# A change to a kernel

A Trainium2 kernel in Tile. Each change is traced through the code before it is run; then its result is given, and at the end why.

## The inputs

From the reference program:

~~~python
D_MODEL = 2048
BATCH = 1
SEQ = 256
DEPTH = 2
N_META = 16
N_MIXERS = 2
N_SC_LAYERS = (DEPTH + 1) // 2
N_GDN_LAYERS = DEPTH // 2
SC_WIDTH = 3
GDN_NK = 16
GDN_NV = 32
GDN_DK = 128
GDN_DV = 128
GDN_QK_DIM = GDN_NK * GDN_DK
GDN_V_DIM = GDN_NV * GDN_DV
GDN_CONV_DIM = 2 * GDN_QK_DIM + GDN_V_DIM
GDN_PROJ_DIM = GDN_CONV_DIM + GDN_V_DIM + 2 * GDN_NV
GDN_CONV_WIDTH = 4
CHUNK = 64
D_FF = ((math.ceil(8 * D_MODEL / 3) + 255) // 256) * 256
NORM_EPS = 1e-6
L2_EPS = 1e-6
kernel_name = "hybrid_shortconv_gdn_meta"
_drawn_inputs = setup_inputs
def setup_inputs(seed: int = 0) -> dict:
    key = jax.random.key(seed)
    ks = jax.random.split(key, 20)
    f32 = jnp.float32
    def nrm(k, shape, fan_in):
        return jax.random.normal(k, shape, f32) * (fan_in ** -0.5)
    def gain(k, shape):
        return 1.0 + 0.02 * jax.random.normal(k, shape, f32)
    return {
        "x": jax.random.normal(ks[0], (BATCH, SEQ, D_MODEL), f32),
        "meta_tokens": jax.random.normal(ks[1], (N_META, D_MODEL), f32),
        "mixer_norm": gain(ks[2], (DEPTH, D_MODEL)),
        "ffn_norm": gain(ks[3], (DEPTH, D_MODEL)),
        "sc_w_in": nrm(ks[4], (N_SC_LAYERS, D_MODEL, 3 * D_MODEL), D_MODEL),
        "sc_conv_w": nrm(ks[5], (N_SC_LAYERS, SC_WIDTH, D_MODEL), SC_WIDTH),
        "sc_w_out": nrm(ks[6], (N_SC_LAYERS, D_MODEL, D_MODEL), D_MODEL),
        "gdn_w_in": nrm(ks[7], (N_GDN_LAYERS, D_MODEL, GDN_PROJ_DIM), D_MODEL),
        "gdn_conv_w": nrm(ks[8], (N_GDN_LAYERS, GDN_CONV_WIDTH, GDN_CONV_DIM), GDN_CONV_WIDTH),
        "gdn_a_log": jnp.log(jax.random.uniform(ks[9], (N_GDN_LAYERS, GDN_NV), f32, 1.0, 16.0)),
        "gdn_dt_bias": 1.0 + 0.1 * jax.random.normal(ks[10], (N_GDN_LAYERS, GDN_NV), f32),
        "gdn_norm_w": gain(ks[11], (N_GDN_LAYERS, GDN_DV)),
        "gdn_w_out": nrm(ks[12], (N_GDN_LAYERS, GDN_V_DIM, D_MODEL), GDN_V_DIM),
        "ffn_w_gate": nrm(ks[13], (DEPTH, D_MODEL, D_FF), D_MODEL),
        "ffn_w_up": nrm(ks[14], (DEPTH, D_MODEL, D_FF), D_MODEL),
        "ffn_w_down": nrm(ks[15], (DEPTH, D_FF, D_MODEL), D_FF),
        "final_norm": gain(ks[16], (D_MODEL,)),
    }
def setup_inputs(seed=0):
    import zlib
    import numpy as np
    out = dict(_drawn_inputs(seed))
    spreads = {}
    factors = {'ffn_norm': 3.412,
     'gdn_dt_bias': 64.0,
     'gdn_norm_w': 40.046,
     'final_norm': 8.417,
     'gdn_a_log': 8.0}
    for name, (base, spread) in spreads.items():
        noise = np.random.default_rng([zlib.crc32(name.encode()), seed]).standard_normal(out[name].shape)
        drawn = base * np.exp(spread * noise) if base else spread * noise
        out[name] = __import__('jax').numpy.asarray(drawn.astype(out[name].dtype))
    for name, factor in factors.items():
        out[name] = (out[name] * factor).astype(out[name].dtype)
    return out
~~~

## The kernel

This version passes the check below. Parts that the changes do not touch are left out, as marked.

~~~python
from contextlib import ExitStack
import concourse.bass as bass
import concourse.tile as tile
from concourse import mybir
from concourse._compat import with_exitstack
F32 = mybir.dt.float32
F32R = mybir.dt.float32r
I32 = mybir.dt.int32
AF = mybir.ActivationFunctionType
ALU = mybir.AluOpType
AX = mybir.AxisListType
PSUM = bass.MemoryType.PSUM
DRAM = bass.MemoryType.DRAM
P = 128
NEG = -3.0e38
EPS = 1e-6
AO = 32
class Dims:
    def __init__(self, D=2048, DFF=5632, NK=16, SEQ=256, META=16, C=68, FS=4, HS=8, PIECE=8, ZE=32, VA=(18, 6, 6, 2), YX=3, VB=8, RATE=1.6):
        self.D, self.DFF, self.NK, self.SEQ, self.META, self.C = D, DFF, NK, SEQ, META, C
        self.FS, self.HS, self.PIECE, self.ZE, self.VA, self.YX, self.VB, self.RATE = FS, HS, PIECE, ZE, VA, YX, VB, RATE
        self.T = SEQ + META
        self.KT = D // P
        self.NF = DFF // P
        self.NV = 2 * NK
        self.N = self.T // C
        self.FT = self.NF // FS
        self.NST = self.NV // HS
        kt = self.KT
        o = 0
        self.off = {}
        for name, w in (("norm", 5 * kt), ("scc", 3 * kt), ("gcc", 4 * (2 * self.NK + self.NV)),
                        ("gnw", 1), ("alog", 1), ("dtb", 1)):
            self.off[name] = o
            o += w
        self.NPAR = o
    def gdn_order(self):
        ze = self.ZE
        seq = [("ba", 0)] + [("k", j) for j in range(self.NK)] + [("z", j) for j in range(ze)]
        seq += [("q", j) for j in range(self.NK)]
        v = [("v", j) for j in range(self.NV)]
        z = [("z", j) for j in range(ze, self.NV)]
        for s in range(self.NST):
            seq += v[:self.VA[s]]
            v = v[self.VA[s]:]
            n = len(z) if s == self.NST - 1 else 0
            seq += z[:n]
            z = z[n:]
            seq += [("o", s * self.KT + j) for j in range(self.KT)]
        return seq
class Stream:
    def __init__(self, nc, tc, ctx, piece_cols, raw_bufs, part_bufs):
        self.nc = nc
        self.raw = ctx.enter_context(tc.tile_pool(name="wraw", bufs=raw_bufs))
        self.par = ctx.enter_context(tc.tile_pool(name="wpar", bufs=part_bufs))
        self.cols = piece_cols
        self.RB, self.SA = raw_bufs, part_bufs - 1
        self.src = []
        self.raws, self.parts = {}, {}
        self.nd = self.ns = self.nu = 0
    def add(self, ap, cols):
        self.src.append((ap, cols))
    def dma(self):
        ap, cols = self.src[self.nd]
        t = self.raw.tile([P, self.cols], F32, tag="raw", name=f"raw{self.nd}")
        self.nc.sync.dma_start(out=t[:, :cols], in_=ap)
        self.raws[self.nd] = t
        self.nd += 1
    def split(self):
        i = self.ns
        cols = self.src[i][1]
        t = self.raws.pop(i)
        hi = self.par.tile([P, self.cols], F32R, tag="whi", name=f"whi{i}")
        lo = self.par.tile([P, self.cols], F32R, tag="wlo", name=f"wlo{i}")
        self.nc.scalar.copy(out=hi[:, :cols], in_=t[:, :cols])
        self.nc.vector.tensor_tensor(out=lo[:, :cols], in0=t[:, :cols],
                                     in1=hi[:, :cols].bitcast(F32), op=ALU.subtract)
        self.parts[i] = (hi, lo)
        self.ns += 1
    def ahead(self):
        n = len(self.src)
        while self.ns < min(n, self.nu + self.SA + 1):
            while self.nd < min(n, self.ns + self.RB):
                self.dma()
            self.split()
    def take(self):
        self.ahead()
        r = self.parts.pop(self.nu)
        self.nu += 1
        return r
class Clockwork:
    def __init__(self):
        self.t = 0
        self.due = []
        self.sides = []
    def later(self, n, fn):
        self.due.append((self.t + n, fn))
    def side(self, gen, rate):
        self.sides.append([gen, rate, 0.0])
    def tick(self):
        self.t += 1
        now = [f for t, f in self.due if t <= self.t]
        self.due = [(t, f) for t, f in self.due if t > self.t]
        for f in now:
            f()
        for s in list(self.sides):
            self.step(s, s[1])
    def step(self, s, budget):
        s[2] += budget
        while s[2] > 0:
            try:
                s[2] -= next(s[0])
            except StopIteration:
                self.sides.remove(s)
                return
    def flush(self):
        while self.due:
            self.t += 1
            now = [f for t, f in self.due if t <= self.t]
            self.due = [(t, f) for t, f in self.due if t > self.t]
            for f in now:
                f()
    def drain(self, until, why=""):
        t = self.t
        while not until():
            assert self.sides or self.due
            self.tick()
        if self.t > t:
            print("drained", self.t - t, why, "at", t)
@with_exitstack
def trunk(ctx: ExitStack, tc: tile.TileContext, d: Dims, xT, par, w_sc, w_sco, w_q, w_k, w_v, w_z, w_ba,
          w_go, w_gu, w_dn, outT):
    nc = tc.nc
    T, KT, NK, NV, C, N, HS = d.T, d.KT, d.NK, d.NV, d.C, d.N, d.HS
    M0, S = d.META, d.SEQ
    NI = NV * N
    CC = C * C
    PK = min(d.PIECE, KT)
    G4 = min(4, NK, KT)
    ck = Clockwork()
    cp = ctx.enter_context(tc.tile_pool(name="const", bufs=1))
    dp = ctx.enter_context(tc.tile_pool(name="scratch", bufs=1, space=DRAM))
    pm = ctx.enter_context(tc.tile_pool(name="pm", bufs=4, space=PSUM))
    st = Stream(nc, tc, ctx, PK * P, 4, 4)
    tp = ctx.enter_context(tc.tile_pool(name="tmp", bufs=2))
    def psum(w):
        return pm.tile([P, 512], F32, tag="mm", name="mm")[:, :w]
    def pieces(nk):
        npc = -(-nk // PK)
        base, ext = divmod(nk, npc)
        return [base + (1 if i < ext else 0) for i in range(npc)]
    def add_unit(ap, nk):
        k0 = 0
        for n in pieces(nk):
            st.add(ap[:, k0 * P:(k0 + n) * P], n * P)
            k0 += n
    def ffn_order(L):
        seq = [("g", 0)]
        for s in range(d.FS):
            if s + 1 < d.FS:
                seq.append(("g", s + 1))
            seq.append(("d", s))
        for kind, s in seq:
            if kind == "g":
                for f in range(s * d.FT, (s + 1) * d.FT):
                    add_unit(w_gu[L, 0, f], KT)
                    add_unit(w_gu[L, 1, f], KT)
            else:
                for j in range(KT):
                    add_unit(w_dn[L, s, j], d.FT)
        return seq
    for j in range(KT):
        for g in range(3):
# ... lines 174 to 176 left out
    seq0 = ffn_order(0)
    gseq = d.gdn_order()
    for kind, j in gseq:
        if kind == "o":
            add_unit(w_go[j // KT, j % KT], HS)
        else:
            add_unit({"ba": [w_ba], "k": w_k, "q": w_q, "z": w_z, "v": w_v}[kind][j], KT)
    seq1 = ffn_order(1)
    def gemm(ps, xs, nk, a, b):
        k = 0
        for n in pieces(nk):
            hi, lo = st.take()
            for i in range(n):
                xh, xl = xs[k]
                wh, wl = hi[:, i * P:(i + 1) * P], lo[:, i * P:(i + 1) * P]
                nc.tensor.matmul(ps, wh, xh[:, a:b], start=(k == 0), stop=False)
                nc.tensor.matmul(ps, wh, xl[:, a:b], start=False, stop=False)
                nc.tensor.matmul(ps, wl, xh[:, a:b], start=False, stop=(k == nk - 1))
# ... lines 195 to 199 left out
    hq = [cp.tile([P, G4, T], F32, name=f"h{g}") for g in range(KT // G4)]
    h = [hq[k // G4][:, k % G4] for k in range(KT)]
    xs = [(cp.tile([P, T], F32R, name=f"xh{k}"), cp.tile([P, T], F32R, name=f"xl{k}")) for k in range(KT)]
    prm = cp.tile([P, d.NPAR], F32, name="prm")
    ones = cp.tile([P, P], F32, name="ones")
    nc.gpsimd.memset(ones, 1.0)
    ident = cp.tile([P, P], F32, name="ident")
    nc.gpsimd.affine_select(out=ident, in_=ones, pattern=[[-1, P]], compare_op=ALU.is_equal, fill=0.0,
                            base=0, channel_multiplier=1)
    nident = cp.tile([P, P], F32, name="nident")
    nc.gpsimd.tensor_scalar(out=nident, in0=ident, scalar1=-1.0, scalar2=None, op0=ALU.mult)
    Rt = cp.tile([P, T], F32, name="Rt")
    R2 = cp.tile([P, T], F32, name="R2")
    def pcol(name, i):
        o = d.off[name] + i
        return prm[:, o:o + 1]
    def rsqrt(pool, out, v, np_, w, tag):
        y = pool.tile([np_, w], F32, tag=tag + "y", name=tag + "y", bufs=1)
        t = pool.tile([np_, w], F32, tag=tag + "t", name=tag + "t", bufs=1)
        nc.vector.tensor_scalar(out=t.bitcast(I32), in0=v.bitcast(I32), scalar1=1, scalar2=None,
                                op0=ALU.logical_shift_right)
        nc.vector.tensor_scalar(out=y.bitcast(I32), in0=t.bitcast(I32), scalar1=-1, scalar2=0x5F3759DF,
                                op0=ALU.mult, op1=ALU.add)
        for it in range(3):
            nc.vector.tensor_tensor(out=t, in0=y, in1=y, op=ALU.mult)
            nc.vector.scalar_tensor_tensor(out=t, in0=v, scalar=-0.5, in1=t, op0=ALU.mult, op1=ALU.mult)
            nc.vector.scalar_tensor_tensor(out=(out if it == 2 else y), in0=t, scalar=1.5, in1=y,
                                           op0=ALU.add, op1=ALU.mult)
    class Norm:
        def __init__(self, idx, a):
            self.idx, self.a, self.n = idx, a, 0
            self.acc = tp.tile([P, T], F32, tag="nacc", name="nacc", bufs=1)
        def split(self, k):
            a = self.a
            hk = h[k][:, a:T]
            xh, xl = xs[k][0][:, a:T], xs[k][1][:, a:T]
            w = pcol("norm", self.idx * KT + k)
            nc.scalar.activation(out=xh, in_=hk, func=AF.Copy, scale=w)
            nc.vector.scalar_tensor_tensor(out=xl, in0=hk, scalar=w, in1=xh.bitcast(F32),
                                           op0=ALU.mult, op1=ALU.subtract)
        def square(self, k):
            a = self.a
            hk = h[k][:, a:T]
            if self.n == 0:
                nc.scalar.activation(out=self.acc[:, a:T], in_=hk, func=AF.Square)
            else:
                sq = tp.tile([P, T], F32, tag="nsq", name="nsq")
                nc.scalar.activation(out=sq[:, a:T], in_=hk, func=AF.Square)
                nc.gpsimd.tensor_tensor(out=self.acc[:, a:T], in0=self.acc[:, a:T], in1=sq[:, a:T], op=ALU.add)
            self.n += 1
        def finish(self):
            a = self.a
            ps = psum(T)
            nc.tensor.matmul(ps[:, a:T], ones, self.acc[:, a:T], start=True, stop=True)
            v = tp.tile([P, T], F32, tag="nv", name="nv", bufs=1)
            nc.vector.tensor_scalar(out=v[:, a:T], in0=ps[:, a:T], scalar1=1.0 / d.D, scalar2=EPS,
                                    op0=ALU.mult, op1=ALU.add)
            rsqrt(tp, Rt[:, a:T], v[:, a:T], P, T - a, "n")
    def split2(pool, x, w, tag, bufs):
        hi = pool.tile([P, w], F32R, tag=tag + "h", name=tag + "h", bufs=bufs)
        lo = pool.tile([P, w], F32R, tag=tag + "l", name=tag + "l", bufs=bufs)
        nc.scalar.copy(out=hi, in_=x)
        nc.vector.tensor_tensor(out=lo, in0=x, in1=hi.bitcast(F32), op=ALU.subtract)
        return hi, lo
    nm = Norm(0, 0)
    nc.scalar.dma_start(out=prm, in_=par)
    for g in range(KT // G4):
        nc.sync.dma_start(out=hq[g], in_=xT[:, g * G4 * T:(g + 1) * G4 * T])
        if st.nd < st.RB:
            st.dma()
    for g in range(KT // G4):
        for k in range(g * G4, (g + 1) * G4):
            nm.split(k)
        if st.ns < st.nd and st.ns <= st.SA:
            st.split()
    def norm0():
        for k in range(KT):
            nm.square(k)
        ck.later(2, norm1)
    def norm1():
        nm.finish()
        nc.vector.tensor_tensor(out=R2, in0=Rt, in1=Rt, op=ALU.mult)
    ck.later(1, norm0)
    with tc.tile_pool(name="scy", bufs=1) as yp, tc.tile_pool(name="sct", bufs=2) as sp:
        ys = [None] * KT
        def sc_post(j, pb, pc, pu):
            cw = [pcol("scc", 3 * j + i) for i in range(3)]
            c2 = sp.tile([P, T], F32, tag="c2", name="c2")
            nc.vector.tensor_tensor(out=c2, in0=pc, in1=R2, op=ALU.mult)
            cu = sp.tile([P, T], F32, tag="cu", name="cu")
            nc.vector.tensor_tensor(out=cu, in0=pu, in1=c2, op=ALU.mult)
            cv = sp.tile([P, T], F32, tag="cv", name="cv")
            nc.scalar.activation(out=cv, in_=cu, func=AF.Copy, scale=cw[2])
            b1 = sp.tile([P, T], F32, tag="b1", name="b1")
# ... lines 294 to 297 left out
            y = sp.tile([P, T], F32, tag="y", name="y")
# ... lines 299 to 310 left out
        def resid(nrm, ps, j, a, mode):
            nc.vector.tensor_tensor(out=h[j][:, a:T], in0=ps, in1=h[j][:, a:T], op=ALU.add)
            if mode:
                if mode == 1:
                    nrm.split(j)
                nrm.square(j)
                if mode == 2:
                    nc.scalar.activation(out=h[j][:, a:T], in_=h[j][:, a:T], func=AF.Copy,
                                         scale=pcol("norm", nrm.idx * KT + j))
                if j == KT - 1:
                    if mode == 1:
                        ck.later(2, nrm.finish)
                    else:
                        nrm.finish()
        for j in range(KT):
            ps = psum(T)
            gemm(ps, ys, KT, 0, T)
            resid(nm, ps, j, 0, 1)
            ck.tick()
    def ffn(seq, a, nxt, last):
        W = T - a
        with tc.tile_pool(name="act", bufs=2 * d.FT) as ap_, tc.tile_pool(name="ft", bufs=2) as fp:
            acts = {}
            def up(s, g1, pu):
                u1 = fp.tile([P, W], F32, tag="u1", name="u1")
                nc.vector.tensor_tensor(out=u1, in0=pu, in1=Rt[:, a:T], op=ALU.mult)
                nc.gpsimd.tensor_tensor(out=u1, in0=u1, in1=g1, op=ALU.mult)
                ck.later(1, lambda: acts[s].append(split2(ap_, u1, W, "a", 2 * d.FT)))
            for kind, s in seq:
                if kind == "g":
                    acts[s] = []
                    for f in range(d.FT):
                        pg, pu = psum(W), psum(W)
                        gemm(pg, xs, KT, a, T)
                        ck.tick()
                        g1 = fp.tile([P, W], F32, tag="g1", name="g1")
                        nc.vector.tensor_tensor(out=g1, in0=pg, in1=Rt[:, a:T], op=ALU.mult)
                        nc.scalar.activation(out=g1, in_=g1, func=AF.Silu)
                        gemm(pu, xs, KT, a, T)
                        up(s, g1, pu)
                        ck.tick()
                else:
                    fin = s == d.FS - 1
                    nm = Norm(nxt, a) if fin else None
                    ck.flush()
                    for j in range(KT):
                        ps = psum(W)
                        gemm(ps, acts[s], d.FT, 0, W)
                        resid(nm, ps, j, a, (2 if last else 1) if fin else 0)
                        ck.tick()
                    del acts[s]
    ffn(seq0, 0, 2, False)
    def dram(name, shape):
        return dp.tile(shape, F32, name=name)
    Gd, Bd, Ed, Ld = dram("Gd", [NV, T]), dram("Bd", [NV, T]), dram("Ed", [NV, T]), dram("Ld", [NV, N])
    Kd, Qd = dram("Kd", [NK, P, T]), dram("Qd", [NK, P, T])
    rkd, rqd = dram("rkd", [NK, T]), dram("rqd", [NK, T])
    KKd = dram("KKd", [NK * N, CC])
    Dd, Ud = dram("Dd", [NI, CC]), dram("Ud", [NI, CC])
    Zd = dram("Zd", [NV, P, S])
    gctx = ExitStack()
    gp = gctx.enter_context(tc.tile_pool(name="gdnc", bufs=1))
    ngb = gp.tile([C, NI], F32, name="btok")
    glb = gp.tile([P, NI], F32, name="glb")
    pc_ = gctx.enter_context(tc.tile_pool(name="pc", bufs=2, space=PSUM))
    pd_ = gctx.enter_context(tc.tile_pool(name="pd", bufs=2, space=PSUM))
    zp = gctx.enter_context(tc.tile_pool(name="zp", bufs=2))
    def psc():
        return pc_.tile([P, 512], F32, tag="c", name="psc")
    def psd():
        return pd_.tile([P, 512], F32, tag="d", name="psd")
    def conv_in(ps, pool, ci):
        x1 = pool.tile([P, T], F32, tag="cx", name="cx")
        nc.vector.tensor_tensor(out=x1, in0=ps, in1=Rt, op=ALU.mult)
        cv = pool.tile([P, T], F32, tag="cc", name="cc")
        nc.scalar.activation(out=cv, in_=x1, func=AF.Copy, scale=pcol("gcc", 4 * ci + 3))
        for i in (1, 2, 3):
            nc.vector.scalar_tensor_tensor(out=cv[:, i:T], in0=x1[:, 0:T - i], scalar=pcol("gcc", 4 * ci + 3 - i),
                                           in1=cv[:, i:T], op0=ALU.mult, op1=ALU.add)
        return cv
    pha = ExitStack()
    ka = pha.enter_context(tc.tile_pool(name="pha", bufs=1))
    kt_ = pha.enter_context(tc.tile_pool(name="phat", bufs=2))
    A = slice(AO, AO + NV)
    Bi = ka.tile([NI, C], F32, name="Bi")
    Gi = ka.tile([NI, C], F32, name="Gi")
    def half(name, w=T):
        return ka.tile([AO + NV, w], F32, name=name)[A]
    def gates(ps):
        ba = ka.tile([AO + NV, T], F32, name="ba")
        nc.vector.tensor_tensor(out=ba, in0=ps[:AO + NV], in1=Rt[:AO + NV], op=ALU.mult)
        bb = ba[:NV]
        nc.scalar.activation(out=bb, in_=bb, func=AF.Exp, scale=-1.0)
        o = d.off["alog"]
# ... lines 405 to 443 left out
        Dw = ka.tile([NI, C, C], F32, tag="W", name="Dw")
# ... lines 445 to 448 left out
        for _ in range(16):
            yield 1.0
        pt = psc()
# ... lines 452 to 455 left out
        nc.gpsimd.dma_start(out=Dd, in_=Dw.rearrange("i s c -> i (s c)"))
        state["gdone"] = True
    onehot = ka.tile([P, 2 * NK - 1], F32, name="onehot")
    nc.gpsimd.memset(onehot, 0.0)
    nc.gpsimd.memset(onehot[:, NK - 1:NK], 1.0)
    state = {}
    def qk_post(kind, j, ps):
        if j == 0:
            state[kind] = (psd(), [])
        pss, raws = state[kind]
        cv = conv_in(ps, kt_, (NK if kind == "k" else 0) + j)
        if j % G4 == 0:
            if kind == "q":
                ck.drain(lambda: state.get("kdone", 0) > j // G4)
            raws.append(ka.tile([P, G4, T], F32, tag=f"raw{j // G4}", name=f"{kind}{j}"))
        kr = raws[-1][:, j % G4]
        sq = kt_.tile([P, T], F32, tag="sq", name="sq")
        nc.scalar.activation(out=kr, in_=cv, func=AF.Silu)
        nc.scalar.activation(out=sq, in_=kr, func=AF.Square)
        def ss():
            nc.tensor.matmul(pss[:NK, :T], onehot[:, NK - 1 - j:2 * NK - 1 - j], sq, start=(j == 0),
                             stop=(j == NK - 1))
            if j == NK - 1:
                ck.side(qk_norm(kind, pss, raws), 1.0)
        ck.later(6, ss)
    def qk_norm(kind, pss, raws):
        rd, Od = (rkd, Kd) if kind == "k" else (rqd, Qd)
        v = kt_.tile([NK, T], F32, tag="qv", name="qv", bufs=1)
        nc.vector.tensor_scalar(out=v, in0=pss[:NK, :T], scalar1=EPS, scalar2=None, op0=ALU.add)
        r = kt_.tile([NK, T], F32, tag="qr", name="qr", bufs=1)
        rsqrt(kt_, r, v, NK, T, "q")
        if kind == "q":
            nc.vector.tensor_scalar(out=r, in0=r, scalar1=P ** -0.5, scalar2=None, op0=ALU.mult)
        nc.gpsimd.dma_start(out=rd, in_=r)
        yield 3.0
        rbs = []
        for g in range(NK // G4 + 1):
            if g < NK // G4:
                rbs.append(kt_.tile([P, G4, T], F32, tag="rb", name="rb"))
                nc.gpsimd.dma_start(out=rbs[g], in_=rd[g * G4:(g + 1) * G4].unsqueeze(0).broadcast_to([P, G4, T]))
            yield 2.0
            if g == 0:
                continue
            g -= 1
            nc.gpsimd.tensor_tensor(out=raws[g], in0=raws[g], in1=rbs[g], op=ALU.mult)
            nc.gpsimd.dma_start(out=Od[g * G4:(g + 1) * G4].rearrange("j p t -> p j t"), in_=raws[g])
            yield 4.0
            if kind == "k":
                for j in range(g * G4, (g + 1) * G4):
                    pk = psc()
                    for n in range(N):
                        kc = raws[g][:, j % G4, n * C:(n + 1) * C]
                        nc.tensor.matmul(pk[:C, n * C:(n + 1) * C], kc, kc, start=True, stop=True)
                    kk = kt_.tile([C, N, C], F32, tag="kk", name="kk")
                    nc.scalar.copy(out=kk.rearrange("s n c -> s (n c)"), in_=pk[:C, :N * C])
                    nc.gpsimd.dma_start(out=KKd[j * N:(j + 1) * N].rearrange("n (s c) -> s n c", s=C), in_=kk)
                    yield 1.0
                state["kdone"] = g + 1
        if kind == "k":
            while not state.get("gdone"):
                yield 1.0
            state["Ww"] = Ww = ka.tile([NI, C, C], F32, tag="W", name="Ww")
            for e in range(2):
                nc.gpsimd.dma_start(out=Ww[e * NI // 2:(e + 1) * NI // 2].rearrange("i s c -> i (s c)"), in_=KKd)
            ck.later(5, lambda: ck.side(inverse(Ww), 1.0))
        else:
            state["qdone"] = True
    def inverse(Ww):
        SP = C // 4
        for s0 in range(0, C, SP):
            dm = ka.tile([NI, SP, C], F32, tag="dm", name="dm", bufs=2)
            nc.gpsimd.dma_start(out=dm.rearrange("i s c -> i (s c)"), in_=Dd[:, s0 * C:(s0 + SP) * C])
            wv = Ww[:, s0:s0 + SP]
            nc.vector.scalar_tensor_tensor(out=wv.rearrange("i s c -> i (s c)"),
                                           in0=wv.rearrange("i s c -> i (s c)"), scalar=-1.0,
                                           in1=dm.rearrange("i s c -> i (s c)"), op0=ALU.mult, op1=ALU.mult)
            nc.vector.tensor_tensor(out=wv, in0=wv, in1=Bi[:, s0:s0 + SP, None].to_broadcast([NI, SP, C]),
                                    op=ALU.mult)
            yield 2.6
        nc.vector.memset(Ww.rearrange("i s c -> i (s c)")[:, 0:CC:C + 1], 1.0)
        for m in range(1, C - 1):
            w = C - 1 - m
            tm = ka.tile([NI, (C // 2) * (C // 2)], F32, tag="dm", name="tm", bufs=2)
            tv = tm[:, :m * w].rearrange("i (a b) -> i a b", a=m)
            nc.vector.tensor_tensor(out=tv, in0=Ww[:, 0:m, m:m + 1].to_broadcast([NI, m, w]),
                                    in1=Ww[:, m:m + 1, m + 1:C].to_broadcast([NI, m, w]), op=ALU.mult)
            nc.vector.tensor_tensor(out=Ww[:, 0:m, m + 1:C], in0=Ww[:, 0:m, m + 1:C], in1=tv, op=ALU.add)
            yield 2 * (0.13 + m * w * 1.05e-3)
        nc.gpsimd.dma_start(out=Ud, in_=Ww.rearrange("i s c -> i (s c)"))
        state["udone"] = True
    def z_post(j, ps):
        z = zp.tile([P, S], F32, tag="z", name="z")
        nc.vector.tensor_tensor(out=z, in0=ps, in1=Rt[:, M0:T], op=ALU.mult)
        nc.scalar.activation(out=z, in_=z, func=AF.Silu)
        nc.gpsimd.dma_start(out=Zd[j], in_=z)
    vts = {}
    ys = {}
    def chunk(n):
        return slice(n * C, (n + 1) * C)
    def pair(j, vp):
        kh = vp.tile([P, T], F32, tag="kh", name="kh")
        nc.sync.dma_start(out=kh, in_=Kd[j])
        qh = vp.tile([P, T], F32, tag="qh", name="qh")
        nc.sync.dma_start(out=qh, in_=Qd[j])
        E, D, U = [], [], []
        for e in range(2):
            g = e * NK + j
            ee = vp.tile([P, T], F32, tag="e", name="e", bufs=4)
            nc.sync.dma_start(out=ee, in_=Ed[g:g + 1, :].broadcast_to([P, T]))
            Dh = vp.tile([C, N, C], F32, tag="Dh", name="Dh", bufs=4)
            nc.sync.dma_start(out=Dh, in_=Dd[g * N:(g + 1) * N].rearrange("n (s c) -> s n c", s=C))
            Uh = vp.tile([C, N, C], F32, tag="Uh", name="Uh", bufs=4)
            nc.sync.dma_start(out=Uh, in_=Ud[g * N:(g + 1) * N].rearrange("n (s c) -> s n c", s=C))
            E.append(ee), D.append(Dh), U.append(Uh)
        yield
        yield
        pk = psc()
        for n in range(N):
            nc.tensor.transpose(pk[:C, n * P:(n + 1) * P], kh[:, chunk(n)], ident)
        kt = vp.tile([C, N * P], F32, tag="kt", name="kt", bufs=2)
        nc.scalar.copy(out=kt, in_=pk[:C, :N * P])
        qg, kd = [], []
        for e in range(2):
            kd.append(vp.tile([C, N], F32, tag="kd", name="kd", bufs=4))
            nc.gpsimd.tensor_copy(out=kd[e], in_=D[e][:, :, C - 1])
            qg.append(vp.tile([P, T], F32, tag="qg", name="qg", bufs=4))
            nc.gpsimd.tensor_tensor(out=qg[e], in0=qh, in1=E[e], op=ALU.mult)
            nc.gpsimd.tensor_tensor(out=E[e], in0=E[e], in1=kh, op=ALU.mult)
        yield
# ... lines 585 to 590 left out
        ot = vp.tile([C, 2, N, P], F32, tag="ot", name="ot", bufs=3)
        ov = vp.tile([C, 2, N], F32, tag="ov", name="ov", bufs=3)
        Sp = None
        for n in range(N):
# ... lines 595 to 601 left out
            r = vp.tile([C, 2 * P], F32, tag="r", name="r")
# ... lines 603 to 608 left out
            vn = vp.tile([C, 2 * P], F32, tag="vn", name="vn")
            vd = vp.tile([C, 2 * P], F32, tag="vd", name="vd")
# ... lines 611 to 624 left out
            if n < N - 1:
                pS = psd()
                nc.tensor.matmul(pS[:, :2 * P], kt[:, n * P:(n + 1) * P], vd, start=True, stop=True)
                Sn = vp.tile([P, 2 * P], F32, tag="S", name="S", bufs=4)
                if n == 0:
                    nc.vector.tensor_copy(out=Sn, in_=pS[:, :2 * P])
                else:
                    for e in range(2):
                        i = (e * NK + j) * N + n
                        cs = slice(e * P, (e + 1) * P)
                        nc.vector.scalar_tensor_tensor(out=Sn[:, cs], in0=Sp[:, cs], scalar=glb[:, i:i + 1],
                                                       in1=pS[:, cs], op0=ALU.mult, op1=ALU.add)
                Sp = Sn
            nc.scalar.copy(out=ot[:, :, n], in_=po[:C, :2 * P].rearrange("c (e v) -> c e v", e=2))
            sq = vp.tile([C, 2, P], F32, tag="sq", name="sq")
            nc.gpsimd.tensor_tensor(out=sq, in0=ot[:, :, n], in1=ot[:, :, n], op=ALU.mult)
            ck.later(1, lambda n=n, sq=sq: nc.vector.tensor_reduce(out=ov[:, :, n], in_=sq, axis=AX.X, op=ALU.add))
        del vts[2 * j], vts[2 * j + 1]
        z = []
        for e in range(2):
            z.append(vp.tile([P, S], F32, tag="zl", name="zl", bufs=4))
            nc.sync.dma_start(out=z[e], in_=Zd[2 * j + e])
        yield 1
        v = ov.rearrange("c e n -> c (e n)")
        nc.vector.tensor_scalar(out=v, in0=v, scalar1=1.0 / P, scalar2=EPS, op0=ALU.mult, op1=ALU.add)
        ro = vp.tile([C, 2 * N], F32, tag="ro", name="ro")
        rsqrt(vp, ro, v, C, 2 * N, "rs")
        for e in range(2):
            nc.gpsimd.tensor_tensor(out=ot[:, e], in0=ot[:, e],
                                    in1=ro[:, e * N:(e + 1) * N, None].to_broadcast([C, N, P]), op=ALU.mult)
        yield
        yield
        y = []
        for e in range(2):
            pt = psc()
            for n in range(N):
                nc.tensor.transpose(pt[:, n * C:(n + 1) * C], ot[:, e, n], ident[:C, :C])
            y.append(vp.tile([P, S], F32, tag="y", name="y"))
            nc.vector.scalar_tensor_tensor(out=y[e], in0=pt[:, M0:T], scalar=pcol("gnw", 0), in1=z[e], op0=ALU.mult,
                                           op1=ALU.mult)
        yield
        for e in range(2):
            ys[2 * j + e] = split2(vp, y[e], S, "y", HS + d.YX)
    def cores(vp):
        live, nxt, core = [], 0, 0
        while nxt < NK or live:
            if (core < 2 and nxt < NK and 2 * nxt + 1 in vts and state.get("udone") and state.get("qdone")
                    and 2 * nxt + 2 - state.get("used", 0) <= HS + d.YX):
                live.append(pair(nxt, vp))
                nxt += 1
                core += 1
            if not live:
                yield 1.0
                continue
            g = live.pop(0)
            try:
                core -= next(g) or 0
                live.append(g)
            except StopIteration:
                pass
            yield 1.0
    vp = None
    nm = None
    for kind, j in gseq:
        if kind == "v" and vp is None:
            ck.drain(lambda: state.get("udone") and state.get("qdone"), "u, q")
            ck.flush()
            pha.close()
            vp = gctx.enter_context(tc.tile_pool(name="vp", bufs=2))
            ck.side(cores(vp), d.RATE)
        if kind == "v":
            ck.drain(lambda: len(vts) < d.VB, f"v {j}")
        if kind == "o":
            s, jj = divmod(j, KT)
            hs = range(s * HS, (s + 1) * HS)
            if jj == 0:
                ck.drain(lambda: all(x in ys for x in hs), f"o {s}")
                if s == d.NST - 1:
                    nm = Norm(3, M0)
            ps = psum(S)
            gemm(ps, [ys[x] for x in hs], HS, 0, S)
            if jj == KT - 1:
                state["used"] = (s + 1) * HS
                for x in hs:
                    del ys[x]
# ... lines 710 to 712 left out
        if kind == "z":
            ps = psum(S)
            gemm(ps, xs, KT, M0, T)
            z_post(j, ps)
            ck.tick()
            continue
        ps = psum(T)
        gemm(ps, xs, KT, 0, T)
        if kind == "ba":
            ck.side(gates(ps), 1.0)
        elif kind in "kq":
            qk_post(kind, j, ps)
        else:
            cv = conv_in(ps, vp, 2 * NK + j)
            vt = vp.tile([P, T], F32, tag="vt", name="vt", bufs=d.VB)
            nc.scalar.activation(out=vt, in_=cv, func=AF.Silu)
            vts[j] = vt
        ck.tick()
    gctx.close()
    ffn(seq1, M0, 4, True)
    for g in range(KT // G4):
        for k in range(g * G4, (g + 1) * G4):
            eng = nc.gpsimd if k % 3 == 2 else nc.vector
            eng.tensor_tensor(out=h[k][:, M0:T], in0=h[k][:, M0:T], in1=Rt[:, M0:T], op=ALU.mult)
        (nc.sync, nc.scalar)[g % 2].dma_start(out=outT[:, g * G4:(g + 1) * G4], in_=hq[g][:, :, M0:T])
    in_program_order(tc)
def in_program_order(tc):
    last = {}
    for i in tc.nc.cur_bb.bb.instructions:
        e = i.engine
        if e in last:
            tc.add_manual_dep(i, last[e].name, mybir.DependencyInfo(mybir.DependencyClass.NoSync,
                                                                    mybir.DependencyReason.DATA),
                              reason="program order")
        last[e] = i
def layout(d, x, meta_tokens, mixer_norm, ffn_norm, sc_w_in, sc_conv_w, sc_w_out, gdn_w_in, gdn_conv_w, gdn_a_log,
           gdn_dt_bias, gdn_norm_w, gdn_w_out, ffn_w_gate, ffn_w_up, ffn_w_down, final_norm):
    import numpy as np
    D, KT, NK, NV, NF = d.D, d.KT, d.NK, d.NV, d.NF
    f = np.float32
    hp = np.concatenate([np.arange(0, NV, 2), np.arange(1, NV, 2)])
    def units(w):
        k, n = w.shape[0] // P, w.shape[1] // P
        return np.ascontiguousarray(w.reshape(k, P, n, P).transpose(2, 1, 0, 3).reshape(n, P, k * P))
    def chan(v):
        return v.reshape(-1, P).T
# ... lines 759 to 776 left out
    ba = np.zeros((D, P), f)
# ... lines 778 to 789 left out
def unlayout(d, o):
    import numpy as np
    return np.ascontiguousarray(o.transpose(2, 1, 0).reshape(d.SEQ, d.D))[None]
_ORDER = ["xT", "par", "w_sc", "w_sco", "w_q", "w_k", "w_v", "w_z", "w_ba", "w_go", "w_gu", "w_dn"]
def kernel(**inputs):
# ... lines 795 to 800 left out
    args = [nc.dram_tensor(n, arrays[n].shape, F32, kind="ExternalInput").ap() for n in _ORDER]
    out = nc.dram_tensor("outT", (P, d.KT, d.SEQ), F32, kind="ExternalOutput").ap()
# ... lines 803 to 807 left out
~~~

## The check

Each version is built for the chip and then run in the instruction-level simulator with its race detector on. The run must end, and the outputs must be finite and agree with the reference within bounds. A version can fail by a data race, a semaphore race, a deadlock, NaN or inf, wrong values, a read of memory that it has not written, or a refusal by the build. The simulator fills memory that was never written with NaN and refuses most reads of bytes that still belong to an earlier tile. Tile gives a tile its slot at its first write; tiles of one tag take their slots in the order in which the code first writes them, while other ready work may be reordered; a deadlock over slots is found when the kernel is built.

## Change 1, to the kernel above

~~~diff
--- before.py
+++ after.py
@@ -16,9 +16,9 @@
 EPS = 1e-6
 AO = 32
 class Dims:
-    def __init__(self, D=2048, DFF=5632, NK=16, SEQ=256, META=16, C=68, FS=4, HS=8, PIECE=8, ZE=32, VA=(18, 6, 6, 2), YX=3, VB=8, RATE=1.6):
+    def __init__(self, D=2048, DFF=5632, NK=16, SEQ=256, META=16, C=68, FS=4, HS=8, PIECE=8, ZE=32, VA=(18, 6, 6, 2), YX=3, VB=8, RATE=1.3, IRATE=0.85, LW=3):
         self.D, self.DFF, self.NK, self.SEQ, self.META, self.C = D, DFF, NK, SEQ, META, C
-        self.FS, self.HS, self.PIECE, self.ZE, self.VA, self.YX, self.VB, self.RATE = FS, HS, PIECE, ZE, VA, YX, VB, RATE
+        self.FS, self.HS, self.PIECE, self.ZE, self.VA, self.YX, self.VB, self.RATE, self.IRATE, self.LW = FS, HS, PIECE, ZE, VA, YX, VB, RATE, IRATE, LW
         self.T = SEQ + META
         self.KT = D // P
         self.NF = DFF // P
@@ -35,11 +35,10 @@
             o += w
         self.NPAR = o
     def gdn_order(self):
-        ze = self.ZE
-        seq = [("ba", 0)] + [("k", j) for j in range(self.NK)] + [("z", j) for j in range(ze)]
-        seq += [("q", j) for j in range(self.NK)]
+        seq = [("ba", 0)] + [("k", j) for j in range(self.NK)] + [("q", j) for j in range(self.NK)]
+        seq += [("z", j) for j in range(self.ZE)]
         v = [("v", j) for j in range(self.NV)]
-        z = [("z", j) for j in range(ze, self.NV)]
+        z = [("z", j) for j in range(self.ZE, self.NV)]
         for s in range(self.NST):
             seq += v[:self.VA[s]]
             v = v[self.VA[s]:]
@@ -55,7 +54,7 @@
         self.par = ctx.enter_context(tc.tile_pool(name="wpar", bufs=part_bufs))
         self.cols = piece_cols
         self.RB, self.SA = raw_bufs, part_bufs - 1
-        self.src = []
+        self.src, self.pool = [], set()
         self.raws, self.parts = {}, {}
         self.nd = self.ns = self.nu = 0
     def add(self, ap, cols):
@@ -73,8 +72,8 @@
         hi = self.par.tile([P, self.cols], F32R, tag="whi", name=f"whi{i}")
         lo = self.par.tile([P, self.cols], F32R, tag="wlo", name=f"wlo{i}")
         self.nc.scalar.copy(out=hi[:, :cols], in_=t[:, :cols])
-        self.nc.vector.tensor_tensor(out=lo[:, :cols], in0=t[:, :cols],
-                                     in1=hi[:, :cols].bitcast(F32), op=ALU.subtract)
+        eng = self.nc.gpsimd if i in self.pool else self.nc.vector
+        eng.tensor_tensor(out=lo[:, :cols], in0=t[:, :cols], in1=hi[:, :cols].bitcast(F32), op=ALU.subtract)
         self.parts[i] = (hi, lo)
         self.ns += 1
     def ahead(self):
@@ -140,11 +139,15 @@
     ck = Clockwork()
     cp = ctx.enter_context(tc.tile_pool(name="const", bufs=1))
     dp = ctx.enter_context(tc.tile_pool(name="scratch", bufs=1, space=DRAM))
-    pm = ctx.enter_context(tc.tile_pool(name="pm", bufs=4, space=PSUM))
+    pm = [None]
     st = Stream(nc, tc, ctx, PK * P, 4, 4)
     tp = ctx.enter_context(tc.tile_pool(name="tmp", bufs=2))
     def psum(w):
-        return pm.tile([P, 512], F32, tag="mm", name="mm")[:, :w]
+        return pm[0].tile([P, 512], F32, tag="mm", name="mm")[:, :w]
+    def psum_pool(bufs):
+        c = ExitStack()
+        pm[0] = c.enter_context(tc.tile_pool(name="pm", bufs=bufs, space=PSUM))
+        return c
     def pieces(nk):
         npc = -(-nk // PK)
         base, ext = divmod(nk, npc)
@@ -177,6 +180,8 @@
     seq0 = ffn_order(0)
     gseq = d.gdn_order()
     for kind, j in gseq:
+        if kind == "z":
+            st.pool.add(len(st.src))
         if kind == "o":
             add_unit(w_go[j // KT, j % KT], HS)
         else:
@@ -261,6 +266,7 @@
         nc.scalar.copy(out=hi, in_=x)
         nc.vector.tensor_tensor(out=lo, in0=x, in1=hi.bitcast(F32), op=ALU.subtract)
         return hi, lo
+    pctx = psum_pool(6)
     nm = Norm(0, 0)
     nc.scalar.dma_start(out=prm, in_=par)
     for g in range(KT // G4):
@@ -275,7 +281,7 @@
     def norm0():
         for k in range(KT):
             nm.square(k)
-        ck.later(2, norm1)
+        ck.later(7, norm1)
     def norm1():
         nm.finish()
         nc.vector.tensor_tensor(out=R2, in0=Rt, in1=Rt, op=ALU.mult)
@@ -319,7 +325,7 @@
                                          scale=pcol("norm", nrm.idx * KT + j))
                 if j == KT - 1:
                     if mode == 1:
-                        ck.later(2, nrm.finish)
+                        ck.later(4, nrm.finish)
                     else:
                         nrm.finish()
         for j in range(KT):
@@ -368,11 +374,13 @@
     KKd = dram("KKd", [NK * N, CC])
     Dd, Ud = dram("Dd", [NI, CC]), dram("Ud", [NI, CC])
     Zd = dram("Zd", [NV, P, S])
-    gctx = ExitStack()
+    ck.flush()
+    pctx.close()
+    gctx = psum_pool(3)
     gp = gctx.enter_context(tc.tile_pool(name="gdnc", bufs=1))
     ngb = gp.tile([C, NI], F32, name="btok")
     glb = gp.tile([P, NI], F32, name="glb")
-    pc_ = gctx.enter_context(tc.tile_pool(name="pc", bufs=2, space=PSUM))
+    pc_ = gctx.enter_context(tc.tile_pool(name="pc", bufs=3, space=PSUM))
     pd_ = gctx.enter_context(tc.tile_pool(name="pd", bufs=2, space=PSUM))
     zp = gctx.enter_context(tc.tile_pool(name="zp", bufs=2))
     def psc():
@@ -388,6 +396,7 @@
             nc.vector.scalar_tensor_tensor(out=cv[:, i:T], in0=x1[:, 0:T - i], scalar=pcol("gcc", 4 * ci + 3 - i),
                                            in1=cv[:, i:T], op0=ALU.mult, op1=ALU.add)
         return cv
+    vc = gctx.enter_context(tc.tile_pool(name="vc", bufs=2))
     pha = ExitStack()
     ka = pha.enter_context(tc.tile_pool(name="pha", bufs=1))
     kt_ = pha.enter_context(tc.tile_pool(name="phat", bufs=2))
@@ -463,15 +472,18 @@
         if j == 0:
             state[kind] = (psd(), [])
         pss, raws = state[kind]
-        cv = conv_in(ps, kt_, (NK if kind == "k" else 0) + j)
-        if j % G4 == 0:
-            if kind == "q":
-                ck.drain(lambda: state.get("kdone", 0) > j // G4)
-            raws.append(ka.tile([P, G4, T], F32, tag=f"raw{j // G4}", name=f"{kind}{j}"))
-        kr = raws[-1][:, j % G4]
+        cv = conv_in(ps, vc, (NK if kind == "k" else 0) + j)
+        if kind == "k":
+            if j % G4 == 0:
+                raws.append(ka.tile([P, G4, T], F32, tag=f"raw{j // G4}", name=f"{kind}{j}"))
+            kr = raws[-1][:, j % G4]
+        else:
+            kr = kt_.tile([P, T], F32, tag="qw", name="qw")
         sq = kt_.tile([P, T], F32, tag="sq", name="sq")
         nc.scalar.activation(out=kr, in_=cv, func=AF.Silu)
         nc.scalar.activation(out=sq, in_=kr, func=AF.Square)
+        if kind == "q":
+            nc.gpsimd.dma_start(out=Qd[j], in_=kr)
         def ss():
             nc.tensor.matmul(pss[:NK, :T], onehot[:, NK - 1 - j:2 * NK - 1 - j], sq, start=(j == 0),
                              stop=(j == NK - 1))
@@ -479,7 +491,7 @@
                 ck.side(qk_norm(kind, pss, raws), 1.0)
         ck.later(6, ss)
     def qk_norm(kind, pss, raws):
-        rd, Od = (rkd, Kd) if kind == "k" else (rqd, Qd)
+        rd = rkd if kind == "k" else rqd
         v = kt_.tile([NK, T], F32, tag="qv", name="qv", bufs=1)
         nc.vector.tensor_scalar(out=v, in0=pss[:NK, :T], scalar1=EPS, scalar2=None, op0=ALU.add)
         r = kt_.tile([NK, T], F32, tag="qr", name="qr", bufs=1)
@@ -487,6 +499,9 @@
         if kind == "q":
             nc.vector.tensor_scalar(out=r, in0=r, scalar1=P ** -0.5, scalar2=None, op0=ALU.mult)
         nc.gpsimd.dma_start(out=rd, in_=r)
+        if kind == "q":
+            state["qdone"] = True
+            return
         yield 3.0
         rbs = []
         for g in range(NK // G4 + 1):
@@ -498,28 +513,23 @@
                 continue
             g -= 1
             nc.gpsimd.tensor_tensor(out=raws[g], in0=raws[g], in1=rbs[g], op=ALU.mult)
-            nc.gpsimd.dma_start(out=Od[g * G4:(g + 1) * G4].rearrange("j p t -> p j t"), in_=raws[g])
+            nc.gpsimd.dma_start(out=Kd[g * G4:(g + 1) * G4].rearrange("j p t -> p j t"), in_=raws[g])
             yield 4.0
-            if kind == "k":
-                for j in range(g * G4, (g + 1) * G4):
-                    pk = psc()
-                    for n in range(N):
-                        kc = raws[g][:, j % G4, n * C:(n + 1) * C]
-                        nc.tensor.matmul(pk[:C, n * C:(n + 1) * C], kc, kc, start=True, stop=True)
-                    kk = kt_.tile([C, N, C], F32, tag="kk", name="kk")
-                    nc.scalar.copy(out=kk.rearrange("s n c -> s (n c)"), in_=pk[:C, :N * C])
-                    nc.gpsimd.dma_start(out=KKd[j * N:(j + 1) * N].rearrange("n (s c) -> s n c", s=C), in_=kk)
-                    yield 1.0
-                state["kdone"] = g + 1
-        if kind == "k":
-            while not state.get("gdone"):
+            for j in range(g * G4, (g + 1) * G4):
+                pk = psc()
+                for n in range(N):
+                    kc = raws[g][:, j % G4, n * C:(n + 1) * C]
+                    nc.tensor.matmul(pk[:C, n * C:(n + 1) * C], kc, kc, start=True, stop=True)
+                kk = kt_.tile([C, N, C], F32, tag="kk", name="kk")
+                nc.scalar.copy(out=kk.rearrange("s n c -> s (n c)"), in_=pk[:C, :N * C])
+                nc.gpsimd.dma_start(out=KKd[j * N:(j + 1) * N].rearrange("n (s c) -> s n c", s=C), in_=kk)
                 yield 1.0
-            state["Ww"] = Ww = ka.tile([NI, C, C], F32, tag="W", name="Ww")
-            for e in range(2):
-                nc.gpsimd.dma_start(out=Ww[e * NI // 2:(e + 1) * NI // 2].rearrange("i s c -> i (s c)"), in_=KKd)
-            ck.later(5, lambda: ck.side(inverse(Ww), 1.0))
-        else:
-            state["qdone"] = True
+        while not state.get("gdone"):
+            yield 1.0
+        Ww = ka.tile([NI, C, C], F32, tag="W", name="Ww")
+        for e in range(2):
+            nc.gpsimd.dma_start(out=Ww[e * NI // 2:(e + 1) * NI // 2].rearrange("i s c -> i (s c)"), in_=KKd)
+        ck.later(10, lambda: ck.side(inverse(Ww), d.IRATE))
     def inverse(Ww):
         SP = C // 4
         for s0 in range(0, C, SP):
@@ -557,6 +567,8 @@
         nc.sync.dma_start(out=kh, in_=Kd[j])
         qh = vp.tile([P, T], F32, tag="qh", name="qh")
         nc.sync.dma_start(out=qh, in_=Qd[j])
+        rq = vp.tile([P, T], F32, tag="rq", name="rq", bufs=1)
+        nc.sync.dma_start(out=rq, in_=rqd[j:j + 1, :].broadcast_to([P, T]))
         E, D, U = [], [], []
         for e in range(2):
             g = e * NK + j
@@ -567,8 +579,9 @@
             Uh = vp.tile([C, N, C], F32, tag="Uh", name="Uh", bufs=4)
             nc.sync.dma_start(out=Uh, in_=Ud[g * N:(g + 1) * N].rearrange("n (s c) -> s n c", s=C))
             E.append(ee), D.append(Dh), U.append(Uh)
-        yield
-        yield
+        for _ in range(d.LW):
+            yield
+        nc.gpsimd.tensor_tensor(out=qh, in0=qh, in1=rq, op=ALU.mult)
         pk = psc()
         for n in range(N):
             nc.tensor.transpose(pk[:C, n * P:(n + 1) * P], kh[:, chunk(n)], ident)
@@ -644,27 +657,27 @@
         for e in range(2):
             z.append(vp.tile([P, S], F32, tag="zl", name="zl", bufs=4))
             nc.sync.dma_start(out=z[e], in_=Zd[2 * j + e])
-        yield 1
-        v = ov.rearrange("c e n -> c (e n)")
-        nc.vector.tensor_scalar(out=v, in0=v, scalar1=1.0 / P, scalar2=EPS, op0=ALU.mult, op1=ALU.add)
-        ro = vp.tile([C, 2 * N], F32, tag="ro", name="ro")
-        rsqrt(vp, ro, v, C, 2 * N, "rs")
-        for e in range(2):
-            nc.gpsimd.tensor_tensor(out=ot[:, e], in0=ot[:, e],
-                                    in1=ro[:, e * N:(e + 1) * N, None].to_broadcast([C, N, P]), op=ALU.mult)
-        yield
-        yield
-        y = []
-        for e in range(2):
+        def tail():
+            v = ov.rearrange("c e n -> c (e n)")
+            nc.vector.tensor_scalar(out=v, in0=v, scalar1=1.0 / P, scalar2=EPS, op0=ALU.mult, op1=ALU.add)
+            ro = vp.tile([C, 2 * N], F32, tag="ro", name="ro")
+            rsqrt(vp, ro, v, C, 2 * N, "rs")
+            for e in range(2):
+                nc.gpsimd.tensor_tensor(out=ot[:, e], in0=ot[:, e],
+                                        in1=ro[:, e * N:(e + 1) * N, None].to_broadcast([C, N, P]), op=ALU.mult)
+            ck.later(4, lambda: back(0))
+            ck.later(5, lambda: back(1))
+        def back(e):
             pt = psc()
             for n in range(N):
                 nc.tensor.transpose(pt[:, n * C:(n + 1) * C], ot[:, e, n], ident[:C, :C])
-            y.append(vp.tile([P, S], F32, tag="y", name="y"))
-            nc.vector.scalar_tensor_tensor(out=y[e], in0=pt[:, M0:T], scalar=pcol("gnw", 0), in1=z[e], op0=ALU.mult,
+            y = vp.tile([P, S], F32, tag="y", name="y")
+            nc.vector.scalar_tensor_tensor(out=y, in0=pt[:, M0:T], scalar=pcol("gnw", 0), in1=z[e], op0=ALU.mult,
                                            op1=ALU.mult)
-        yield
-        for e in range(2):
-            ys[2 * j + e] = split2(vp, y[e], S, "y", HS + d.YX)
+            def done():
+                ys[2 * j + e] = split2(vp, y, S, "y", HS + d.YX)
+            ck.later(1, done)
+        ck.later(2, tail)
     def cores(vp):
         live, nxt, core = [], 0, 0
         while nxt < NK or live:
@@ -678,21 +691,25 @@
                 continue
             g = live.pop(0)
             try:
-                core -= next(g) or 0
+                next(g)
                 live.append(g)
             except StopIteration:
-                pass
+                core -= 1
             yield 1.0
     vp = None
     nm = None
+    def open_vp():
+        nonlocal vp
+        pha.close()
+        vp = gctx.enter_context(tc.tile_pool(name="vp", bufs=2))
+        ck.side(cores(vp), d.RATE)
     for kind, j in gseq:
-        if kind == "v" and vp is None:
-            ck.drain(lambda: state.get("udone") and state.get("qdone"), "u, q")
-            ck.flush()
-            pha.close()
-            vp = gctx.enter_context(tc.tile_pool(name="vp", bufs=2))
-            ck.side(cores(vp), d.RATE)
+        if vp is None and state.get("udone"):
+            open_vp()
         if kind == "v":
+            if j == d.VB - 1 and vp is None:
+                ck.drain(lambda: state.get("udone"), "u")
+                open_vp()
             ck.drain(lambda: len(vts) < d.VB, f"v {j}")
         if kind == "o":
             s, jj = divmod(j, KT)
@@ -723,18 +740,21 @@
         elif kind in "kq":
             qk_post(kind, j, ps)
         else:
-            cv = conv_in(ps, vp, 2 * NK + j)
-            vt = vp.tile([P, T], F32, tag="vt", name="vt", bufs=d.VB)
+            cv = conv_in(ps, vc, 2 * NK + j)
+            vt = vc.tile([P, T], F32, tag="vt", name="vt", bufs=d.VB)
             nc.scalar.activation(out=vt, in_=cv, func=AF.Silu)
             vts[j] = vt
         ck.tick()
+    ck.flush()
     gctx.close()
+    pctx = psum_pool(6)
     ffn(seq1, M0, 4, True)
     for g in range(KT // G4):
         for k in range(g * G4, (g + 1) * G4):
             eng = nc.gpsimd if k % 3 == 2 else nc.vector
             eng.tensor_tensor(out=h[k][:, M0:T], in0=h[k][:, M0:T], in1=Rt[:, M0:T], op=ALU.mult)
         (nc.sync, nc.scalar)[g % 2].dma_start(out=outT[:, g * G4:(g + 1) * G4], in_=hq[g][:, :, M0:T])
+    pctx.close()
     in_program_order(tc)
 def in_program_order(tc):
     last = {}
~~~

### Trace

1. The diff, hunk by hunk.
 - `Dims`: `RATE` 1.6 to 1.3, new `IRATE=0.85`, `LW=3`.
 - `gdn_order`: q units now precede the 32 z units.
 - `Stream`: a set `pool` picks `nc.gpsimd` for some `lo` subtractions; z units register one piece each.
 - PSUM: `pm` becomes a reopened pool, 6 banks, then 3 in the GDN part, then 6. `pc_` goes from 2 to 3.
 - Delays: `norm1` 2 to 7 ticks, `nrm.finish` 2 to 4. `ck.flush()` is added before each pool switch.
 - New pool `vc` holds tags `cx`, `cc` and `vt` (8 slots).
 - q: the raw value goes to `Qd[j]` through new tag `qw`; `rqd` is applied in `pair` through new tag `rq`, bufs=1.
 - `pair`: its tail becomes callbacks `tail`, `back`, `done`; a core is freed at `StopIteration`.
 - `open_vp` closes `pha` once `udone` is set; the flush and the `qdone` condition there are gone.

2. PSUM banks. Each `[P, 512]` F32 tile is one 2 KiB bank, and the Trainium skill's PSUM page gives eight. The first phase has 6. GDN has 3 + 3 + 2 = 8. The last has 6. `ck.flush()` precedes both `pctx.close()` and `gctx.close()`, so a pending `nrm.finish` still finds the open `pm[0]`. Closed.

3. Do the longer norm delays let a reader of `Rt` be emitted before its writer? After the last short-conv `resid` at tick t, `finish` is due at t+4. The loop's `ck.tick()` gives t+1. In `ffn`, `gemm(pg, ...)`, then `ck.tick()`, then `g1` reads `Rt`. If `gemm` held no tick, that read would come at t+2, with a stale `Rt`. Part of `gemm` is left out, so the count stays open until step 4.

4. The printed code bounds the tick count. `ck.later(6, ss)` reads `sq`, whose pool has two slots. With one tick per unit, `ss(j)` would follow the gemm of unit j+5. ScalarE would already be stuck at the square of unit j+2, ahead of the weight `scalar.copy` that gemm j+4 needs. That is a cycle, yet this code passes in the first version. With one tick per piece, a 16-tile unit gives 2 inside and 1 outside. From `qk_post(j)` at t: t+1, gemm j+1 to t+3, t+4, gemm j+2 to t+6, so `ss(j)` comes just before the third `sq`. The passing code therefore points to a tick per piece.

5. Step 3 with that count: t+1, two ticks in `gemm(pg)` to t+3, then t+4 runs `finish`, then `g1` reads `Rt`. It fits exactly. For `norm1`, `norm0` runs at tick 1 and `norm1` at tick 8. Three gemms of two pieces, each with an outer tick, give 9 before the first `sc_post`. The short-conv loop is left out, so its outer ticks are not confirmed; this remains a residual risk. The other two users of `finish` are followed by `ck.flush()`.

6. Weight split on GpSimd. `st.pool.add(len(st.src))` runs before `add_unit`, so the first of each z unit's two pieces is marked. Inputs and output lie in SBUF, so the no-PSUM rule for GpSimd holds. The F32R output is the dtype VectorE wrote before. `raw` comes from sync earlier, `hi` from ScalarE earlier. The Trainium skill does not say whether GpSimd takes an F32R output.

7. Is q complete when `pha.close()` runs? k ends near tick 51; its norm starts near 57 and yields 3 + 10 + 16 + 16 = 45, reaching about 102. The inverse is queued 10 ticks later. It costs 4·2.6 + 66·0.26 + 0.0021·50116 ≈ 133, or 156 ticks at 0.85, so `udone` comes near 268. q ends near tick 99 and its last `ss` about 6 later; `qk_norm("q")` then sets `qdone` on its first step. No `ss` callback is left, and `cores` still tests `qdone`. The lost flush removes nothing that `pha` needs.

8. q data. `Qd[j]` is written from `kr`, and `rqd` from `r`, already scaled by `P ** -0.5`. `pair` loads both and multiplies `qh` by the broadcast row before `qg` reads it. Row j is the partition that `onehot` selects for head j. The product is the former value, and both DRAM tiles are written before `qdone`.

9. `rq` has one slot; can two pairs lock? Steps: A1, A2, B1, A3, B2, A4. B1's DMA sits on sync before A4's `tensor_tensor` that frees A's `rq`, so sync waits for GpSimd. A cycle needs GpSimd work ahead of A4 that depends on a later sync DMA. In steady state C and D start the same way, and the `tail` of the pair just ended is such work: its GpSimd multiply waits on a VectorE `rsqrt`, behind any split emitted earlier. D1 is two steps after that end, and at 1.3 per tick that is at least one tick later. `tail` is due two ticks after the end, so at most one unit (two pieces) lies between. After split i, raws i+1 to i+3 are already queued, so those splits need no raw behind D1. No cycle.

10. Other slots with delayed readers.
 - `ot`, 3 slots: D reuses A's slot; counted directly, A ends at step 2M-2 and D's fifth call is 2M+11.
 - That is 13 steps, about 10 ticks, against `back(1)` at tick 7.
 - `y`, 2 slots: A's `done` calls come at +7 and +8. B ends at least two ticks after A, so its `back` calls come at +8 and +9, each after the `done` whose slot it takes.
 - `ov`: the last reduce is due after 1 tick, `tail` after 2.

11. `vt` and progress. At most v0 to v6 fill seven slots before `vp` exists. At j = 7, if `vp` is not yet open, the drain waits for `udone`, then opens `vp`. v8 waits for `del vts`. With `used` 0, pairs 0 to 4 may start, freeing ten; v17 then sees seven live. The first o stage needs pairs 0 to 3. No hang.

12. SBUF in the `vp` phase, visible bytes per partition: constants 57484, stream 49152, `tmp` 6528, `gp` 1024, `zp` 2048, `vc` 13056, `vp` 78368, together 207660 against about 212992. Tiles in the left-out `pair` lines are not counted, so the total cannot be formed. `cx`, `cc`, `vt` were in `vp` before, so the growth here is only `rq`, 1088 bytes. In the `pha` phase the visible sum is about 195800, grown by 8704 for `vt` and 2176 for `qw`; most of the `gates` tiles are unseen. Space stays a modest risk.

13. Weighing. No certain fault was found. The riskiest new access is the single-slot `rq`; it is closed by the three queued raws (`while self.nd < min(n, self.ns + self.RB)`) and the two-tick `tail`. Residual risks, in the order met: a space refusal at build, and `norm1` at tick 8 against the unseen short-conv loop. The forecast is a pass.

Verdict before the run: it passes the check (chance of passing: 79 in 100).

### Result

The version deadlocked.

~~~text
DeadlockException: Deadlock detected!
Tile y_22342 (needed by I-22343, InstTensorScalarPtr from kernel.py::675) is waiting for a slot of tag 'y' (without tag= or offset=, a tile's tag is its name) of pool 'vp' (bufs=2); all of that tag's slots are held by y_22310, y_22335.
Tile raw633_22421 (needed by I-22422, InstDMACopy from kernel.py::65) is waiting for a slot of tag 'raw' of pool 'wraw' (bufs=4); all of that tag's slots are held by raw629_22218, raw630_22275, raw631_22312, raw632_22385.
If the tiles on a line above must be live at the same time, raise bufs= for their tag or give some of them another tag.
  line 823, in kernel: with tile.TileContext(nc) as tc:
~~~

## Trying a fix

Line one: `y_22342`, written by I-22343 in `back`, needs `y_22310` or `y_22335` freed; their readers are not yet emitted. Line two follows: VectorE stops in order, so the split releasing `raw629` cannot finish. Trace step 10 assumed two ticks between pair ends. With no next pair admitted, B ends two steps after A; a two-step tick makes that one tick. Likely pairs 7 and 8: `used` 8 refuses pair 9, since 20 - 8 exceeds 11. At A's end+7, `due` runs A's `back(1)`, B's `back(0)`, then A's `done`: three writes on two slots. The change's `ck.later(1, done)` set this off. Each `y` needs its readers before the next write; splitting inside `back` gives that at any gap, without space.

~~~diff
--- before.py
+++ after.py
@@ -675,7 +675,5 @@
             nc.vector.scalar_tensor_tensor(out=y, in0=pt[:, M0:T], scalar=pcol("gnw", 0), in1=z[e], op0=ALU.mult,
                                            op1=ALU.mult)
-            def done():
-                ys[2 * j + e] = split2(vp, y, S, "y", HS + d.YX)
-            ck.later(1, done)
+            ys[2 * j + e] = split2(vp, y, S, "y", HS + d.YX)
         ck.later(2, tail)
     def cores(vp):
~~~

Both readers of each `y` now precede any later `y` write, so two slots suffice even if two pairs end in one tick. The 11 `yh` and `yl` slots stay bounded by the `used` test, and no space is added. ScalarE may wait on VectorE inside `back`, but only for work already emitted. Left are faults the deadlock hid: the single `rq` slot in later stages, the last phase, and the numerical check. Chance of passing: 77 in 100.

The patched version passed the check.

The run confirms the patch, though not on a chip, and it does not test the pair numbers 7 and 8. The patch cures the fault: `y`'s readers are emitted with its write. It gives up the tick between multiply and split. "Each `y` needs its readers before the next write" is too strict: two slots need them before the next but one. More `bufs` on tag `y` is another place to mend, untried here, at the cost of space.

## Why change 1 failed

The deciding rule: on in-order engines, no reader of a tile may stand, directly or through a chain of waits, behind the write that takes its slot. Here the VectorE subtraction in `done` stands behind I-22343 on VectorE. It comes from the message, the stated slot order and the code order that `in_program_order(tc)` fixes on each engine. In the first kernel both `y` writes stood in one generator step and their splits in the pair's next one; the round robin of `live` let a leader at least one step ahead split before the trailing pair wrote.

On a chip. The build stops while the instructions are being ordered, so no program exists and nothing reaches a chip.

The trace in hindsight. Step 10 went wrong: "B ends at least two ticks after A". It assumed the steady alternation, where a newly started pair takes a step between the two ends and makes the gap three steps. The start test in `cores` can refuse that pair. Replaying `step` at 1.3 and `tick`'s due list for a gap of two steps would have shown that a two-step tick puts B's `back(0)` ahead of A's `done` for `e` 0.

Step 4's tick per piece was wrong too. After `raw631_22312` and the other five ids of its take, only twelve ids, the matmuls of four tiles, come before the `pt` of `y_22335`, so a tick falls inside an eight-tile piece. The write of `y_22310` directly precedes that take, which is piece 625 counted from 0 and so the second of its unit; a tick therefore falls between the pieces too. The tick counts of steps 5 and 7 are therefore too low, though this fault does not come from that.

Step 12 undercounted `vp`: its printed tiles, with their slots, take 80544 bytes, 2176 more than stated, which brings the visible sum to 209836.

Step 11 used the start test for progress only. Step 13 therefore ranked `rq` as the riskiest access and left `y` out. Its space and `norm1` risks did not materialise: the patched version passes with the 7-tick delay kept.

To carry over. When generator steps become timed callbacks, replay the due list for two pairs ending at the smallest gap that the rate allows, including when the start test admits no new pair, and check that no reader stands behind the write that needs its slot.
